# A change to a kernel

A Trainium2 kernel in raw Bass. Each change is traced through the code before it is run; then its result is given, and at the end why.

## The inputs

From the reference program:

~~~python
D_MODEL = 1024
BATCH = 1
SEQ = 512
DEPTH = 4
N_MIXERS = 3
EPS = 1e-6
CHUNK = 128
A_WIDTH = 2 * D_MODEL
A_GROUPS = 8
A_GROUP_DIM = A_WIDTH // A_GROUPS
HEAD_DIM = 128
B_HEADS = D_MODEL // HEAD_DIM
B_PATTERNS = ((128, 1), (512, 4), (2048, 16))
N_B_GROUPS = len(B_PATTERNS)
B_WIDTH = B_HEADS * HEAD_DIM
B_IN_WIDTH = 3 * N_B_GROUPS * B_WIDTH + B_WIDTH
ROPE_DIM = HEAD_DIM // 4
ROPE_THETA = 500000.0
POOL_SIZES = (2, 4, 8, 16)
N_POOL = len(POOL_SIZES)
C_WIDTH = 2 * D_MODEL
C_GROUP = C_WIDTH // N_POOL
N_A = (DEPTH + 2) // 3
N_B = (DEPTH + 1) // 3
N_C = DEPTH // 3
DEPTH_2 = 2
GRID_W = 64
CTX_LEN = 256
N_LAYERS_A = (DEPTH_2 + 2) // N_MIXERS
N_LAYERS_B = (DEPTH_2 + 1) // N_MIXERS
N_LAYERS_C = DEPTH_2 // N_MIXERS
N_MOD = 6
HEAD_DIM_2 = 64
N_HEADS = D_MODEL // (2 * HEAD_DIM_2)
V_HEAD_DIM = 2 * HEAD_DIM_2
Q_BLOCK = 128
ROPE_THETA_2 = 10000.0
D_FF = 4 * D_MODEL
HYENA_EMB_DIM = 33
HYENA_FILTER_ORDER = 64
HYENA_SHORT_WIDTH = 3
CONV_WIDTH = 31
def setup_inputs(seed=0):
    out = dict(first_inputs(seed))
    for name, value in second_inputs(seed + 1).items():
        if name != "x":
            out[name + "_2"] = value
    return out
def setup_inputs(seed=0):
    import zlib
    import numpy as np
    out = dict(_drawn_inputs(seed))
    spreads = {}
    factors = {'b_q_gain': 7.577,
     'b_k_gain': 6.677,
     'norm_mix_pre_2': 3.272,
     'norm_mix_post_2': 4.014,
     'norm_mlp_pre_2': 3.641,
     'norm_mlp_post_2': 4.183,
     'attn_lambda_2': 8.0,
     'attn_subln_2': 7.015,
     'hy_b_in_2': 5.621,
     'hy_b_short_2': 6.767,
     'hy_filt_freq_2': 5.085,
     'hy_b_out_2': 8.0}
    for name, (base, spread) in spreads.items():
        noise = np.random.default_rng([zlib.crc32(name.encode()), seed]).standard_normal(out[name].shape)
        drawn = base * np.exp(spread * noise) if base else spread * noise
        out[name] = jnp.asarray(drawn.astype(out[name].dtype))
    for name, factor in factors.items():
        out[name] = (out[name] * factor).astype(out[name].dtype)
    return out
~~~

## The kernel

This version passes the check below. Parts that the changes do not touch are left out, as marked.

~~~python
from contextlib import ExitStack
import numpy as np
import concourse.bass as bass
from concourse import mybir
F32 = mybir.dt.float32
F32R = mybir.dt.float32r
BF16 = mybir.dt.bfloat16
ALU = mybir.AluOpType
ACT = mybir.ActivationFunctionType
AX = mybir.AxisListType
P = 128
S = 512
D = 1024
KD = D // P
TT = S // P
# ... lines 16 to 50 left out
class Signal:
    def __init__(self, sem, step, counted):
        self.sem, self.step, self.counted = sem, step, counted
        self.n, self.at = 0, {}
    def did(self, *event):
        self.n += self.step
        self.at[event] = self.n
        return self.sem, self.step
    def also(self, *event):
        self.at[event] = self.n
    def of(self, *event):
        return self.sem, (self.counted[event] if self.counted is not None else 1)
# ... lines 63 to 65 left out
    def then_inc(self, *a):
        return self
    def wait_ge(self, *a):
        return self
    def sem_inc(self, *a):
        return self
    def matmul(self, *a, **k):
        return self
# ... lines 74 to 89 left out
def panels_of(I):
    src, at = [], {}
    def add(w, k0, n0, *name):
        at[name] = len(src)
# ... lines 94 to 98 left out
        for half in range(2):
# ... lines 100 to 110 left out
    mixer_a("A0", 0)
# ... lines 112 to 136 left out
    mlp("M0", 0)
# ... lines 138 to 141 left out
    mlp("M1", 1)
    return src, at
def setting(nc, ctx, I):
    E = Env()
# ... lines 146 to 150 left out
    E.x = sb("x", [P, KD, S])
    E.Yh, E.Yl = phase(("Yh", [P, KD, S], F32R), ("Yl", [P, KD, S], F32R))
    _, E.hdX = phase(("overYl7", [P, 2 * KD - 1, S], F32), ("hdX", [64, S], F32))
    E.fY, = phase(("fY", [P, 2 * KD, S], F32))
    E.wtH, _, E.pwH = phase(("wtH", [P, TT, 512], F32), ("overY1", [P, TT, S], F32), ("pwH", [P, 4, S], F32))
    sb("overY", [P, 2 * KD, S])
    E.Wr, = phase(("Wr", [P, SLOTS, 2048], F32))
    E.Wl = sb("Wl", [P, SLOTS, 2048], F32R)
    E.Wh = sb("Wh", [P, SLOTS, 2048], F32R)
    E.ones, E.ident = sb("ones", [P, P]), sb("ident", [P, P])
    E.PK = sb("PK", [P, NCOL])
    E.mod = sb("mod", [P, 112])
    E.GC = sb("GC", [P, 2, 5, KD])
    E.sc2 = sb("sc2", [P, KD, 2])
    E.eps = sb("eps", [P, 2])
    E.acc = sb("acc", [P, S])
    E.rc = sb("rc", [P, 2, TT])
    E.rs = sb("rs", [P, 2, S])
    E.sq = sb("sq", [P, 2, S])
    E.tmp = sb("tmp", [P, 4, S])
    E.ps = [ctx.enter_context(nc.psum_tensor(f"ps{b}", [P, S], F32)) for b in range(4)]
    E.psx = ctx.enter_context(nc.psum_tensor("psx", [P, 4, S], F32))
    E.psf = E.psx[:].rearrange("p b n -> p (b n)")
    E.tmpf = E.tmp[:].rearrange("p b n -> p (b n)")
    E.kspec = nc.dram_tensor("kspec", (2, TT, P, D), F32).ap()
    sb("line", [P, 16])
    with ExitStack() as over:
        E.Ah, E.Al = sb("Ah", [P, KD, S], F32R, over), sb("Al", [P, KD, S], F32R, over)
        E.stage, E.rows = phase(("stage", [P, TT, D], F32), ("rows", [P, 4, P], F32))
        E.vA, E.wsT, E.bA, E.szA, E.modw, E.macc, E.ssA, E.vst = phase(
            ("vA", [P, TT, AW], F32), ("wsT", [P, 8, P], F32), ("bA", [P, 8, P], F32), ("szA", [P, 2, S], F32),
            ("modw", [P, 2, 2, 512], F32), ("macc", [P, 512], F32), ("ssA", [P, 16], F32), ("vst", [P, 2, S], F32))
        E.QB, E.KB, E.VB, E.maskB, E.PB, E.ropeB, E.stB = phase(
            ("QB", [P, 3, 2, S], F32), ("KB", [P, 3, 2, S], F32), ("VB", [P, 3, TT, 256], F32),
            ("maskB", [P, 27 * P], BF16), ("PB", [P, 2304], F32), ("ropeB", [32, 2, S], F32),
            ("stB", [P, TT, 4], F32))
        E.xcC, E.s0C, E.s1C, E.Ch, E.Cl, E.szC, E.cntC = phase(
            ("xcC", [P, 2, S + 16], F32), ("s0C", [P, S + 16], F32), ("s1C", [P, S + 16], F32),
            ("Ch", [P, 4, S], F32R), ("Cl", [P, 4, S], F32R), ("szC", [P, 4, S], F32), ("cntC", [P, 4, S], F32))
        (E.QD1, E.KD1, E.VD1, E.QD0, E.KD0, E.VD0, E.Uh, E.Ul, E.PD, E.ropeD, E.stD, E.colF) = phase(
            ("QD1", [P, 2, S], F32), ("KD1", [P, 2, NK], F32), ("VD1", [P, TT + CT, 256], F32),
            ("QD0", [P, 2, S], F32), ("KD0", [P, 2, NK], F32), ("VD0", [P, TT + CT, 256], F32),
            ("Uh", [P, KD, CTX], F32R), ("Ul", [P, KD, CTX], F32R), ("PD", [P, 2, NK], F32),
            ("ropeD", [P, 2, S], F32), ("stD", [P, 24], F32), ("colF", [P, 16], F32))
        E.cst, E.xctx, E.csq, E.zF, E.kF, E.aF, E.hdF, E.w1F, E.w2F = phase(
            ("cst", [P, CT, D], F32), ("xctx", [P, KD, CTX], F32), ("csq", [P, 4, CTX], F32), ("zF", [33, S], F32),
            ("kF", [64, S], F32), ("aF", [64, S], F32), ("hdF", [64, 2, S], F32), ("w1F", [33, 64], F32), ("w2F", [64, 2, 64], F32))
        _, E.hsF, E.tabF = phase(("overD1", [P, 8, S], F32), ("hsF", [P, 2, 2, TT, 512], F32), ("tabF", [P, 2, TT, 256], F32))
        E.yt, = phase(("yt", [P, KD, S], F32))
        E.x0H, E.wH, _, E.uH = phase(("x0H", [P, KD, S], F32), ("wH", [P, KD, S], F32), ("over1", [P, 2, TT, 512], F32),
                                     ("uH", [P, 2, S + 2], F32))
    E.dlF, E.woF, E.decF, E.kcF = phase(("dlF", [P, D], F32), ("woF", [64, 2 * D], F32), ("decF", [P, 2, S], F32), ("kcF", [P, 2, 2, 512], F32))
    E.leave, = phase(("leave", [P, TT, D], F32))
    E.kS11, _, E.tabI, _, E.tabH, E.kS10, _, E.soH = phase(
        ("kS11", [P, 2, 2, 512], F32), ("overAh", [P, TT, S], F32), ("tabI", [P, 2, 2, 512], F32), ("over0", [P, TT + 2 * KD, S], F32),
        ("tabH", [P, 2, TT, 256], F32), ("kS10", [P, 2, 2, 512], F32), ("overu", [P, TT, 512], F32), ("soH", [P, 512], F32))
    _, E.sumH = phase(("over00", [P, 4 * KD + TT, S], F32), ("sumH", [P, 4, S], F32))
    E.kS0 = E.fY[:].rearrange("p (w h f) n -> p w h f n", w=2, h=2)[:, :, 1, :, :]
    E.p1D = E.rs[:].rearrange("p a n -> p (a n)")[:, 0:NK]
    E.wsr = E.vst[:].rearrange("p a n -> p (a n)").rearrange("p (g n) -> p g n", g=8)
    E.QD, E.KD, E.VD = (E.QD0, E.QD1), (E.KD0, E.KD1), (E.VD0, E.VD1)
    E.lamD = E.PD[:, 0, 0:256].rearrange("p (a n) -> p a n", a=4)
    E.panels, E.at = panels_of(I)
    E.I = I
# ... lines 215 to 229 left out
def shift(E, l, c, k, ctx=False):
# ... lines 231 to 233 left out
    E.signals = {n: Signal(s, step, counted and counted[n]) for n, (s, step) in sems.items()}
    E.T, E.X, E.HI, E.LO, E.A, E.V, E.G = (E.signals[n] for n in ("tile", "aux", "hi", "lo", "act", "dve", "pool"))
    E.RAW = [E.signals[f"raw{s}"] for s in range(SLOTS)]
    E.MODW = [E.signals["modw0"], E.signals["modw1"]]
    E.STK = [E.signals[f"stk{n}"] for n in range(4)]
# ... lines 239 to 256 left out
def pool_program(E, pool):
    A, V, G, HI, LO, X = E.A, E.V, E.G, E.HI, E.LO, E.X
    x, tmp = E.x, E.tmp
# ... lines 260 to 270 left out
    def norm(L, hi, lo, cols=S):
        for k in range(1, KD, 2):
            pool.wait_ge(*A.of("nh", L, k))
            pool.tensor_tensor(lo[:, k, :], tmp[:, k % 4, 0:cols], hi[:, k, :].bitcast(F32), ALU.subtract).then_inc(*G.did("h", L, k))
# ... lines 275 to 284 left out
        for half in range(2):
# ... lines 286 to 326 left out
    def post(L, half=None):
# ... lines 328 to 331 left out
        if half is not None:
# ... lines 333 to 342 left out
    def attention():
        norm("D", E.Ah, E.Al)
        norm("U", E.Uh, E.Ul, CTX)
# ... lines 346 to 348 left out
        for half in range(2):
# ... lines 350 to 356 left out
    def mlp(L, half=None):
        norm(L, E.Ah, E.Al)
        for iq in range(4):
            for n in range(4):
                ahead(L, "i", iq, n)
                if L == "M0" and iq + n == 0:
# ... lines 363 to 384 left out
            pool.tensor_tensor(t, sums[:, 3, :], ks, ALU.mult).then_inc(*G.did("H", "mr", half, fi))
            pool.tensor_tensor(mi, sums[:, 2, :], ks, ALU.mult).then_inc(*G.did())
            pool.tensor_tensor(u, sums[:, 3, :], kc, ALU.mult).then_inc(*G.did("H", "mi", half, fi))
# ... lines 388 to 390 left out
            pool.tensor_tensor(mi, mi, u, ALU.add).then_inc(*G.did("H", "mirror", half, fi))
# ... lines 392 to 406 left out
    mixer_a("A0")
    G.also("end", "A0")
    mixer_b()
    G.also("end", "B")
    mixer_c()
    G.also("end", "C")
    mixer_a("A3")
    G.also("end", "A3")
    attention()
    G.also("end", "D")
    mlp("M0", 1)
    G.also("end", "M0")
    hyena()
# ... lines 420 to 426 stand in the diff
    def into(b):
        if b in emptied:
            pe.wait_ge(*emptied[b])
    def begin(*name):
        pe.wait_ge(*LO.of(E.at[name]))
        return E.at[name]
    def used(p):
        T.also("used", p)
    def mm3(o, ah, al, bh, bl, first, last):
        pe.matmul(o, ah, bh, start=first, stop=False)
# ... lines 437 to 440 left out
    def tile_f(p, n, hi, lo, b, event, emptied_by, ready=None, kt=KD, cols=S):
        into(b)
        for k in range(kt):
            if ready:
                pe.wait_ge(*ready(k))
            m = mm3(bank[b][:, 0:cols], part(E.Wh, p, k, n * P, n * P + P, kt), part(E.Wl, p, k, n * P, n * P + P, kt),
                    hi[:, k, :], lo[:, k, :], k == 0, k == kt - 1)
        m.then_inc(*T.did(*event))
        emptied[b] = emptied_by
    def tile_t(p, pair, hi, lo, b, event, emptied_by, ready=None):
        into(b)
# ... lines 452 to 457 left out
        m.then_inc(*T.did(*event))
        emptied[b] = emptied_by
    def first_f(L, p, banks, events, emptied_by):
        for b in banks:
            into(b)
        for k in range(KD):
# ... lines 464 to 468 left out
            for f, b in enumerate(banks):
                m = pe.matmul(bank[b], part(E.Wh, p, k, f * P, f * P + P, KD), Al[:, k, :], start=False, stop=(k == KD - 1))
                if k == KD - 1:
                    m.then_inc(*T.did(*events[f]))
                    emptied[b] = emptied_by[f]
    def first_t(L, p):
        for t in range(TT):
            into(t)
        for k in range(KD):
            pe.wait_ge(*A.of("nh", L, k))
            for t in range(TT):
                for W in (E.Wh, E.Wl):
                    pe.matmul(bank[t][:, 0:256], Ah[:, k, t * P:(t + 1) * P], part(W, p, k, 0, 256, KD), start=(k == 0 and W is E.Wh), stop=False)
# ... lines 482 to 486 left out
        for t in range(TT):
            emptied[t] = V.of(L, "v", 0, t // 2)
# ... lines 489 to 492 left out
    def awake(n):
        into(5)
        for _ in range(n):
            pe.matmul(bank[5][:, 0:P], ident[:], ones[:], start=True, stop=True)
    def rms_sum(src, o, event, cols=S):
        for t in range(cols // P):
            m = pe.matmul(o[:, t:t + 1], src[:, t * P:(t + 1) * P], ones[:, 0:1], start=True, stop=True)
        m.then_inc(*X.did(*event))
    def rms_spread(o, event):
        for t in range(TT):
            m = pe.matmul(o[:, t * P:(t + 1) * P], rc[:, 0, t:t + 1].to_broadcast([P, P]), ident[:], start=True, stop=True)
        m.then_inc(*X.did(*event))
    def norm_sums(L, before):
        into(6)
        awake(10)
        pe.wait_ge(*V.of("acc", before))
        rms_sum(E.acc, psx[:, 2, :], ("rsum", L))
        emptied[6] = A.of("rsq", L)
        into(7)
        awake(3)
        pe.wait_ge(*V.of("rinv", L))
# ... lines 514 to 521 stand in the diff
                context(n)
            p = begin(L, "o", half, n)
            for f in range(2):
                c = 2 * n + f
                tile_f(p, f, Yh, Yl, c % 4, (L, "o", half, c), V.of(L, "o", half, c), y_ready(L, half) if c < 2 else None)
            used(p)
    def preamble():
        pe.wait_ge(*E.signals["ld_x"].of(TT - 1))
        pe.wait_ge(*E.signals["ld_ident"].of())
        pe.wait_ge(*V.of("ones"))
        for k in range(KD):
            b = k % 4
            into(b)
            for t in range(TT):
                m = pe.transpose(bank[b][:, t * P:(t + 1) * P], E.stage[:, t, k * P:(k + 1) * P], ident[:])
            m.then_inc(*X.did("x_t", k))
            emptied[b] = V.of("x", k)
            if k:
                pe.wait_ge(*A.of("xsq", k - 1))
                square_sum(k - 1, ("xss", k - 1))
        pe.wait_ge(*A.of("xsq", KD - 1))
        square_sum(KD - 1, ("summed", "A0"))
        emptied[6] = A.of("rsq", "A0")
        pe.wait_ge(*E.signals["ld_rows"].of(sum(len(p) for p in PACKS) - 1))
        off = 0
        for n, p in enumerate(PACKS):
            r = sum(c for _, c in p)
            m = pe.transpose(psx[:, 0, off:off + r], E.rows[0:r, n, :], ident[0:r, 0:r])
# ... lines 550 to 556 stand in the diff
        def mod_sum(nb):
            whos = (0, 1) if j == 0 and nb < 4 else (0,)
            if nb == 0:
                into(5)
            for who in whos:
                pe.wait_ge(*V.of("mac", L, nb, who))
                t = E.szA[:, 0, :] if who else E.macc[:]
                for r in range(4):
                    c = nb * 4 + 64 * who + r
                    m = pe.matmul(psx[:, 1, c:c + 1], t[:, r * P:(r + 1) * P], ones[:, 0:1], start=True, stop=True)
                m.then_inc(*X.did("modsum", L, nb, who))
# ... lines 568 to 578 left out
        for g in range(8):
            b = 2 + g // 4
            into(4 + b)
            m = pe.transpose(psx[:, b, (g % 4) * P:(g % 4) * P + P], E.wsr[:, g, :], ident[:])
            if g % 4 == 3:
                m.then_inc(*X.did(L, "wsT", g // 4))
                emptied[4 + b] = V.of(L, "wsT", g // 4)
        for half in range(2):
            for q in range(4 * half, 4 * half + 4):
# ... lines 588 to 593 left out
                for f in range(2):
                    into(4 + 2 * f)
# ... lines 596 to 599 left out
                    emptied[4 + 2 * f] = V.of(L, "mixr", q, f)
# ... lines 601 to 605 left out
            if half:
                T.also("h_end", L)
                emptied[5] = V.of("mod", L)
            out(L, half)
    def mixer_b():
        QB, KB, VB, PB = E.QB, E.KB, E.VB, E.PB
        turn = (7, 2, 3)
        norm_sums("B", "A0")
        def ssq(i, t):
            r = t % 2
            into(6 + r)
            pe.wait_ge(*A.of("B", "sq", i, t))
            pe.matmul(psx[:, 2 + r, :], ones[:], sq[:, r, :], start=True, stop=True).then_inc(*X.did("B", "ssq", i, t))
            emptied[6 + r] = A.of("B", "sqrt", i, t)
        def scores(i, u):
            hh, j = B_UNITS[u]
            for b in (4, 5, 6):
                into(b)
# ... lines 624 to 632 left out
            for pos, g, t, c in runs:
                m = pe.matmul(psf[:, pos * P:(pos + c) * P], QB[:, g, hh, j * P:(j + 1) * P], KB[:, g, hh, t * P:(t + c) * P],
                              start=True, stop=True)
            m.then_inc(*X.did("B", "s", i, u))
            for b in (4, 5, 6):
                emptied[b] = V.of("B", "sc", i, u)
        def flip(i, n):
# ... lines 640 to 642 left out
            into(b)
            pe.wait_ge(*V.of("B", "pn", i, u))
            for r in range(w):
                m = pe.transpose(bank[b][:, r * P:(r + 1) * P], PB[:, po + r * P:po + (r + 1) * P], ident[:])
            m.then_inc(*X.did("B", "flip", i, n))
            X.also("B", "flipped", i, u)
            emptied[b] = (A if n % 2 else V).of("B", "fe", i, n)
        def values(i, n):
# ... lines 651 to 653 left out
            if q0 == 0 and u % TT == 0:
                into(hh)
# ... lines 656 to 661 left out
            if q0 + 4 >= len(bl) and u % TT == TT - 1:
                emptied[hh] = V.of("B", "yz", i, hh)
# ... lines 664 to 725 left out
    def context(n):
# ... lines 727 to 729 left out
        if n < 3:
            into(7)
# ... lines 732 to 735 left out
            emptied[7] = V.of("F", "a", n)
        if n < 2:
            for pair in (2 * n, 2 * n + 1):
                b = 4 + 2 * (pair % 2)
                into(b)
                for k in (2 * pair, 2 * pair + 1):
                    for t in range(CT):
                        m = pe.transpose(bank[b][:, k % 2 * CTX + t * P:k % 2 * CTX + (t + 1) * P], E.cst[:, t, k * P:(k + 1) * P], ident[:])
                m.then_inc(*X.did("U", "ct", pair))
                emptied[b] = V.of("U", "cx", pair)
        if n in (1, 2):
            if n == 1:
                into(5)
            for k in range(4 * n - 4, 4 * n):
                pe.wait_ge(*A.of("U", "csq", k))
                pe.matmul(psx[:, 1, 0:CTX], ones[:], E.csq[:, k % 4, :], start=(k == 0), stop=(k == KD - 1)).then_inc(
                    *X.did(*(("U", "css", k) if k < KD - 1 else ("summed", "U"))))
            emptied[5] = A.of("rsq", "U")
    def beside(half, n, e):
# ... lines 755 to 761 stand in the diff
                pe.wait_ge(*E.signals["ld_t"].of(1))
        into(b)
        for k in (2 * e, 2 * e + 1):
            m = pe.matmul(bank[b], E.tabF[:, w, k, fi * P:(fi + 1) * P], E.hsF[:, half, w, k, :], start=(k == 2 * e), stop=(k == 2 * e + 1))
        m.then_inc(*X.did("F", "k", half, fi, w, e))
        emptied[b] = A.of("F", "odd" if e else "even", half, fi, w)
    def post(L, last, half=None):
        beside(half, 0, 0)
        into(7)
        if half is None:
            awake(10)
        pe.wait_ge(*V.of("acc", L))
        rms_sum(E.acc, psx[:, 3, :], ("rsum2", L))
        if half is None:
            awake(3)
        pe.wait_ge(*V.of("rinv2", L))
        rms_spread(psx[:, 3, :], ("spread2", L))
        emptied[7] = V.of("pt", L, 6)
        if last:
            return
        beside(half, 0, 1)
        beside(half, 1, 0)
        into(6)
        for k in range(KD):
            pe.wait_ge(*A.of("psq", L, k))
# ... lines 787 to 795 stand in the diff
        def tile(i, s):
            b = d_bank(i, s)
            if s < 2:
                p = begin("D", "q", i)
                tile_f(p, s, Ah, Al, b, ("D", "q", i, s), A.of("D", "q", i, s))
                if s == 1:
                    used(p)
            elif s in (2, 4):
                f = s // 2 - 1
                p = begin("D", "k", i)
                tile_f(p, f, Ah, Al, b, ("D", "kl", i, f), A.of("D", "kl", i, f))
                if f and i:
                    used(p)
            elif s == 3:
                p = begin("D", "k", i)
                into(b)
                for f in range(2):
                    for k in range(KD):
                        if i + f == 0:
                            pe.wait_ge(*h_ready("U")(k))
# ... lines 816 to 818 left out
                emptied[b] = V.of("D", "kc", i)
# ... lines 820 to 825 left out
                tile_t(p, pair, hi, lo, b, ("D", "v", i, u), V.of("D", "v", i, u))
                if u == 2:
                    used(p)
        def scores(g):
            i, h, j = g // 8, g // TT % 2, g % TT
            for b in (4, 5, 6, 7):
                into(b)
# ... lines 833 to 835 left out
            for k0, k1 in ((0, S), (S, NK)):
                for r in range(2):
                    m = pe.matmul(psf[:, 2 * S * r + k0:2 * S * r + k1], q[64 * r:64 * r + 64, h, j * P:(j + 1) * P], k[64 * r:64 * r + 64, h, k0:k1], start=True, stop=True)
                    if k0:
                        m.then_inc(*X.did("D", "s", g))
            emptied[4] = emptied[5] = A.of("D", "exp", g, 0)
            emptied[6] = emptied[7] = A.of("D", "exp", g, 1)
        def flip(g):
            into(0)
            pe.wait_ge(*V.of("D", "cmb", g))
            for t in range(4):
                m = pe.transpose(bank[0][:, t * P:(t + 1) * P], E.PD[:, g % 2, t * P:(t + 1) * P], ident[:])
            m.then_inc(*X.did("D", "f0", g))
            emptied[0] = A.of("D", "e0", g)
            into(1)
            for t in range(2):
                m = pe.transpose(bank[1][:, t * P:(t + 1) * P], E.PD[:, g % 2, (4 + t) * P:(5 + t) * P], ident[:])
            m.then_inc(*X.did("D", "f1", g))
            emptied[1] = V.of("D", "e1", g)
        def values(g):
            i, h, j = g // 8, g // TT % 2, g % TT
            c = 2 * (g % 2)
            if j == 0:
                into(2)
            if g % 8 == 0:
                pe.wait_ge(*V.of("D", "v", i, 2))
            for t in range(6):
# ... lines 863 to 866 left out
                m = pe.matmul(bank[2][:, j * P:(j + 1) * P], E.VD[i % 2][:, t, h * P:(h + 1) * P], tmpf[:, c * S + t * P:c * S + (t + 1) * P],
                              start=(t == 0), stop=(t == 5))
            m.then_inc(*X.did("D", "pv", g))
            emptied[2] = A.of("D", "hc", g // TT)
        def sums(h):
            b = 6 if h == D_HEADS - 1 else 0
            pe.wait_ge(*A.of("D", "hc", h))
            into(b)
            rms_sum(sq[:, 0, :], bank[b], ("D", "rs", h))
            emptied[b] = A.of("D", "rq", h)
        def spread(h):
            b = 6 if h == D_HEADS - 1 else 0
            into(b)
            pe.wait_ge(*V.of("D", "ri", h))
            rms_spread(bank[b], ("D", "sp", h))
            emptied[b] = V.of("D", "yn", h)
        def first_out(p, heads):
            for k in heads:
                pe.wait_ge(*y_ready("D", 0)(k))
                for c in range(2):
                    if k == 0:
                        into(c)
                    m = mm3(bank[c], part(E.Wh, p, k, c * P, c * P + P, KD), part(E.Wl, p, k, c * P, c * P + P, KD), Yh[:, k, :], Yl[:, k, :],
                            k == 0, k == KD - 1)
                    if k == KD - 1:
                        m.then_inc(*T.did("D", "o", 0, c))
                        emptied[c] = V.of("D", "o", 0, c)
        def filt(half, t, r):
# ... lines 895 to 899 left out
            into(3)
            pe.matmul(bank[3], lhs, E.woF[:, r * D + c0:r * D + c0 + 512], start=True, stop=True).then_inc(*X.did("F", "w", half, t, r))
            emptied[3] = V.of("F", "m2" if r else "m1", half, t)
        def step(n, f):
# ... lines 904 to 915 left out
            if n >= 6 and (n - 3) % TT == 3:
                spread((n - 3) // TT)
# ... lines 918 to 926 left out
            if n == 23:
                T.also("h_end", "D")
            step(n, FILTER_AT.get(n))
        p = begin("D", "o", 0, 0)
        first_out(p, range(3))
        sums(D_HEADS - 1)
        first_out(p, range(3, 5))
        spread(D_HEADS - 1)
        first_out(p, range(5, KD))
        used(p)
# ... lines 937 to 946 stand in the diff
                if iq + n == 0:
                    first_f(L, p, (0, 1), [(L, "i", 0, c) for c in range(2)], [A.of(L, "relu", 0, c) for c in range(2)])
                    used(p)
                    continue
                for f in range(2):
                    c = 2 * n + f
                    tile_f(p, f, Ah, Al, c % 4, (L, "i", iq, c), A.of(L, "relu", iq, c))
                used(p)
            if iq == 3:
                T.also("h_end", L)
# ... lines 957 to 965 stand in the diff
                b = 4 + k
                into(b)
                pe.wait_ge(*V.of("H", "w", 4 * half + k))
                w = E.wH[:, 4 * half + k, :].rearrange("p (i e) -> p e i", e=2)
                for t in range(TT):
                    m = pe.transpose(bank[b][:, t * P:(t + 1) * P], w[:, t // 2, t % 2 * P:(t % 2 + 1) * P], ident[:])
                m.then_inc(*X.did("H", "t", half, k))
                emptied[b] = V.of("H", "wt", half, k)
        def forward(half, fi, b0):
            if half + fi == 0:
# ... lines 976 to 978 left out
            for w in range(2):
                for e in range(2):
                    b = b0 + 2 * w + e
                    into(b)
                    for k in (2 * e, 2 * e + 1):
                        m = pe.matmul(bank[b], E.tabH[:, w, k, fi * P:(fi + 1) * P], wt[:, k, :], start=(k == 2 * e), stop=(k == 2 * e + 1))
                    emptied[b] = V.of("H", "pre" if e else "ys", half, fi)
            m.then_inc(*X.did("H", "f", half, fi))
        def back(half, n, b):
            into(b)
# ... lines 989 to 994 left out
            emptied[b] = V.of("H", "y", 0, 4 * half + n)
# ... lines 996 to 1002 left out
                    tile_f(p, f, Ah, Al, (nb + f) % 4, ("H", "i", m, part_, f), A.of("H", "u", m, part_, f))
# ... lines 1004 to 1026 left out
    def output():
        for q in range(2):
            pe.wait_ge(*V.of("px", "M1", 4 * q + 2))
            pe.wait_ge(*G.of("px", "M1", 4 * q + 3))
            for t in range(TT):
                b = (4, 5, 6, 3, 0, 1, 2, 7)[4 * q + t]
                into(b)
                for k in range(4):
                    m = pe.transpose(bank[b][:, k * P:(k + 1) * P], x[:, 4 * q + k, t * P:(t + 1) * P], ident[:])
# ... lines 1036 to 1040 left out
    mixer_a("A0", 0, None)
    end("A0")
# ... lines 1043 to 1050 left out
    mlp("M0", False, 1)
    end("M0")
    hyena()
    mlp("M1", True)
    output()
def act_program(E, act):
    T, X, A, V, G, HI, RAW, MODW, STK = E.T, E.X, E.A, E.V, E.G, E.HI, E.RAW, E.MODW, E.STK
    x, tmp, tmpf, sq, rc, rs, psx, psf, ps, eps, acc = E.x, E.tmp, E.tmpf, E.sq, E.rc, E.rs, E.psx, E.psf, E.ps, E.eps, E.acc
# ... lines 1059 to 1067 left out
            split(p)
    def gate(before):
        act.wait_ge(*T.of("end", before))
        act.wait_ge(*X.of("end", before))
        act.wait_ge(*V.of("end", before))
        act.wait_ge(*G.of("end", before))
    def inverse(o, n_feat, done, event):
        act.wait_ge(*X.of(*done))
        act.activation(rc[:, 0, 0:TT], o[:, 0:TT], ACT.Sqrt, bias=eps[:, 0:1], scale=1.0 / n_feat).then_inc(*A.did(*event))
    def root(L, summed, cols=S):
        act.wait_ge(*X.of("summed", summed))
# ... lines 1079 to 1091 stand in the diff
            if bias and k % 2:
                act.activation(hi[:, k, :], t, ACT.Identity, bias=bias(k)).then_inc(*A.did("nh0", L, k))
                act.activation(t, t, ACT.Identity, bias=bias(k)).then_inc(*A.did("nh", L, k))
            elif bias:
                act.activation(hi[:, k, :], t, ACT.Identity, bias=bias(k)).then_inc(*A.did("nh", L, k))
            else:
                act.activation(hi[:, k, :], t, ACT.Copy).then_inc(*A.did("nh", L, k))
        if half is not None:
            halves(half, 3)
    def out(L, half, squares, src, before):
        for n in range(4):
            beside = L == "A3" and half
            if beside and n < 2:
                context(n)
            if n == 3 and squares and not beside:
                act.activation(rc[:, 1, 0:1], eps[:, 0:1], ACT.Sqrt).then_inc(*A.did())
            if squares:
                for f in range(2):
# ... lines 1110 to 1113 left out
                    act.activation(sq[:, c % 2, :], src[:, c, :], ACT.Square).then_inc(*A.did(L, "osq", c))
                    if beside and f == 0 and n < 3:
# ... lines 1116 to 1118 left out
            if beside and n == 2:
                root("U", "U", CTX)
    def context(n):
        for k in range(4 * n, 4 * n + 4):
            act.wait_ge(*V.of("U", "cx", k // 2))
            if n:
                act.wait_ge(*X.of("U", "css", k - 4))
            act.activation(E.csq[:, k % 4, :], E.xctx[:, k, :], ACT.Square).then_inc(*A.did("U", "csq", k))
    def preamble():
        act.dma_start(E.ident[:], I["k_ident"]).then_inc(*E.signals["ld_ident"].did())
# ... lines 1129 to 1131 left out
            for name, cnt in p:
                act.dma_start(E.rows[r:r + cnt, n, :], flat_rows(I[name])).then_inc(*E.signals["ld_rows"].did(c))
                r += cnt
                c += 1
        act.wait_ge(*V.of("eps"))
        act.activation(rc[:, 1, 0:1], eps[:, 0:1], ACT.Sqrt).then_inc(*A.did())
        for k in range(KD):
            act.wait_ge(*V.of("x", k))
            if k >= 2:
                act.wait_ge(*X.of("xss", k - 2))
# ... lines 1142 to 1148 stand in the diff
        act.activation(E.sc2[:, :, 0], E.PK[:, COL["c_2"]:COL["c_2"] + KD], ACT.Silu).then_inc(*A.did())
        act.activation(E.sc2[:, :, 1], E.PK[:, COL["c_ctx_2"]:COL["c_ctx_2"] + KD], ACT.Silu).then_inc(*A.did("sc2"))
    def mixer_a(L, j, before, y_before):
        ssA = E.ssA
        if before:
            gate(before)
        else:
            act.wait_ge(*X.of("PK"))
        act.dma_start(E.wsr, I["a_w_s"][j].rearrange("g i j -> i g j")).then_inc(*E.signals["ld_a"].did(L, "ws"))
        act.dma_start(E.bA[:].rearrange("p g n -> p (g n)"),
                      I["a_b_s"][j].rearrange("g i -> (g i)").partition_broadcast(P)).then_inc(*E.signals["ld_a"].did(L, "bs"))
        norm(L, E.Ah, before, summed=None if before else L)
# ... lines 1161 to 1167 left out
        for n in range(8):
# ... lines 1169 to 1173 left out
            for u in range(2):
# ... lines 1175 to 1178 left out
                for jj in range(2):
# ... lines 1180 to 1182 left out
                    act.activation(sq[:, jj, 0:256], ps[b][:, jj * 256:(jj + 1) * 256] if n else ps[b + jj][:, 0:256], ACT.Square,
# ... lines 1184 to 1219 left out
    def mixer_b():
# ... lines 1221 to 1225 left out
        gate("A0")
# ... lines 1227 to 1229 left out
        norm("B", E.Ah, "A0", summed=None)
        def sqrt(i, t):
# ... lines 1232 to 1235 left out
            act.activation(rs[:, r, :], psx[:, 2 + r, :], ACT.Sqrt, bias=eps[:, 0:1], scale=1.0 / P).then_inc(*A.did("B", "sqrt", i, t))
# ... lines 1237 to 1242 left out
        def gates(i, f):
            act.wait_ge(*T.of("B", "z", i, f))
            act.wait_ge(*X.of("B", "ssq", i, 10 + f))
            act.activation(sq[:, f, :], ps[2 + f][:], ACT.Silu).then_inc(*A.did("B", "z", i, f))
        for i in range(4):
            t = 0
            for g in range(3):
                for qk in range(2):
                    for f in range(2):
# ... lines 1252 to 1259 left out
                        act.activation(sq[:, t % 2, :], ps[b][:], ACT.Square).then_inc(*A.did("B", "sq", i, t))
# ... lines 1261 to 1276 left out
            for n in range(len(B_GROUPS) + 2):
# ... lines 1278 to 1289 left out
                if whole is not None and whole % TT == TT - 1:
# ... lines 1291 to 1298 left out
    def y(i, hh):
        act.wait_ge(*V.of("B", "yz", i, hh))
        if i + hh == 0:
            act.wait_ge(*T.of("A0", "o", 1, 7))
        act.activation(Yh[:, 2 * i + hh, :], rs[:, hh, :], ACT.Copy).then_inc(*A.did("B", "yh", i, hh))
    def mixer_c():
# ... lines 1305 to 1307 left out
        norm("C", E.Ah, "B", summed=None)
# ... lines 1309 to 1348 left out
        act.dma_start(colF[0:64, 2:3], I["hy_filt_b2_2"][0, 1].rearrange("(p a) -> p a", a=1)).then_inc(*LDF.did(5))
        act.dma_start(colF[0:64, 3:4], I["hy_filt_freq_2"][0].rearrange("(p a) -> p a", a=1)).then_inc(*LDF.did(6))
        act.dma_start(colF[:, 4:9], I["k_tcol"]).then_inc(*LDF.did(7))
    def post(L, last, half=None):
        inverse(psx[:, 3, :], D, ("rsum2", L), ("rsq2", L))
        A.also("post_in", L)
        if last:
            return
        for i, k in enumerate(POST_ORDER):
            act.wait_ge(*(G if k % 2 else V).of("px", L, k))
# ... lines 1359 to 1370 stand in the diff
            act.activation(spectrum(E, n)[:, 1 + e, :], psx[:, b - 4, :] if b >= 4 else ps[b][:], ACT.Copy).then_inc(*A.did("F", o, half, fi, w))
    def keep(half, pair):
        for n in (2 * pair, 2 * pair + 1):
            fi, w = BESIDE[n]
            act.wait_ge(*G.of("F", "kc", half, fi, w))
            act.dma_start(E.kspec[w].rearrange("(r f) p n -> f p r n", r=2)[fi, :, :, half * 512:half * 512 + 512],
                          spectrum(E, n)[:, 0:2, :]).then_inc(*STK[half + 2 * pair].did(n))
    def attention():
        PD, stD, p1D = E.PD, E.stD, E.p1D
        gate("A3")
        act.activation(E.hdX[:], E.hdF[:, 0, :], ACT.Copy).then_inc(*A.did("F", "hdx"))
        norm("D", E.Ah, "A3", lambda k: shift(E, 0, 0, k), None)
        norm("U", E.Uh, None, lambda k: shift(E, 0, 0, k, True), None, CTX)
# ... lines 1384 to 1402 left out
        def exp(g, r):
# ... lines 1404 to 1410 left out
            act.activation(p1D if r else PD[:, g % 2, :], psf[:, 2 * S * r:2 * S * r + NK], ACT.Exp, bias=stD[:, o + 2 + r:o + 3 + r], scale=0.125,
# ... lines 1412 to 1423 left out
        for n in range(D_UNITS + 3):
# ... lines 1425 to 1440 left out
            if 1 <= n <= D_UNITS and (n - 1) % TT == 3:
# ... lines 1442 to 1445 left out
                act.activation(sq[:, 0, :], ps[2][:], ACT.Square).then_inc(*A.did("D", "hs", h))
                act.activation(acc[:], ps[2][:], ACT.Copy).then_inc(*A.did("D", "hc", h))
            if n >= 5 and (n - 2) % TT == 3:
                h = (n - 2) // TT
                inverse(psx[:, 2, :] if h == D_HEADS - 1 else ps[0][:], P, ("D", "rs", h), ("D", "rq", h))
# ... lines 1451 to 1459 left out
    def mlp(L, l, summed, last, half=None):
        if L == "M0":
# ... lines 1462 to 1464 left out
        norm(L, E.Ah, {"M0": "D", "M1": "H"}[L], lambda k: shift(E, l, 3, k), summed, half=0 if L == "M0" else None)
        ahead(L, "i", 0, 0)
        for iq in range(4):
            for n in range(4):
                for c in (2 * n, 2 * n + 1):
# ... lines 1470 to 1480 left out
                    if c == 0:
                        act.wait_ge(*T.of(*((L, "o", iq - 1, 7) if iq else ({"M0": "D", "M1": "H"}[L], "o", 0, 7))))
                    if L == "M0" and iq == 0 and c in (2, 5):
                        act.wait_ge(*STK[2 * (c // 4)].of(1 + 2 * (c // 4)))
                    act.activation(Yh[:, c, :], tmp[:, b, :], ACT.Copy).then_inc(*A.did(L, "yh", iq, c))
                if L == "M0" and iq + n == 0:
# ... lines 1487 to 1489 left out
                if L == "M0" and iq == 0 and n == 1:
# ... lines 1491 to 1493 left out
    def hyena():
        LDH = E.signals["ld_h"]
        gate("M0")
        norm("H", E.Ah, "M0", lambda k: shift(E, 1, 0, k), "M0+", half=1)
# ... lines 1498 to 1568 left out
    mixer_a("A0", 0, None, None)
    A.also("end", "A0")
# ... lines 1571 to 1578 left out
    mlp("M0", 0, "D+", False, 1)
    A.also("end", "M0")
    hyena()
    A.also("end", "H")
    mlp("M1", 1, "H+", True)
    A.also("end", "M1")
    output()
def dve_program(E, dve):
    T, X, A, V, G, MODW = E.T, E.X, E.A, E.V, E.G, E.MODW
    x, tmp, sq, rc, rs, psx, psf, ps, eps, acc, mod, GC, yt = (
        E.x, E.tmp, E.sq, E.rc, E.rs, E.psx, E.psf, E.ps, E.eps, E.acc, E.mod, E.GC, E.yt)
    Yh, Yl = E.Yh, E.Yl
    def gate(before):
        dve.wait_ge(*T.of("end", before))
        dve.wait_ge(*X.of("end", before))
        dve.wait_ge(*A.of("end", before))
        dve.wait_ge(*G.of("end", before))
    def pinned():
        dve.sem_inc(E.pins, 1)
    def inverse(asked, event):
        dve.wait_ge(*A.of(*asked))
        dve.reciprocal(rc[:, 0, 0:TT], rc[:, 0, 0:TT]).then_inc(*V.did(*event))
    def root(L, cols=S):
        r = rs[:, 0, 0:cols]
# ... lines 1603 to 1616 stand in the diff
            if bias:
                dve.scalar_tensor_tensor(lo[:, k, :], tmp[:, k % 4, 0:cols], bias(k), hi[:, k, :].bitcast(F32), ALU.add, ALU.subtract).then_inc(*V.did("h", L, k))
            else:
                dve.tensor_tensor(lo[:, k, :], tmp[:, k % 4, 0:cols], hi[:, k, :].bitcast(F32), ALU.subtract).then_inc(*V.did("h", L, k))
        for k in range(KD):
            if k >= 4 and k % 2:
                dve.wait_ge(*G.of("h", L, k - 4))
            dve.scalar_tensor_tensor(tmp[:, k % 4, 0:cols], src[:, k, :], gain(k), r, ALU.mult, ALU.mult).then_inc(*V.did("nt", L, k))
            if k % 2:
                low(k - 1)
# ... lines 1627 to 1639 left out
    def square(L, c):
        dve.wait_ge(*A.of(L, "osq", c))
        dve.wait_ge(*(V.of("acc1", L, c - 1) if c else V.of("acc0", L)))
        dve.tensor_tensor(acc[:], acc[:], sq[:, c % 2, :], ALU.add).then_inc(*V.did("acc1", L, c))
# ... lines 1644 to 1661 left out
    def low(src, k, hi_done, event):
        dve.wait_ge(*hi_done)
        dve.tensor_tensor(Yl[:, k, :], src, Yh[:, k, :].bitcast(F32), ALU.subtract).then_inc(*V.did(*event))
    def rope(q, cs, spare, event):
# ... lines 1666 to 1670 left out
        dve.tensor_tensor(q, q, cs[:, 0, :], ALU.mult).then_inc(*V.did(*event))
        return t
    def preamble():
        dve.memset(E.ones[:], 1.0).then_inc(*V.did("ones"))
# ... lines 1675 to 1680 left out
    def mixer_a(L, j, layer, before):
# ... lines 1682 to 1730 left out
        for half in range(2):
            for q in range(4 * half, 4 * half + 4):
                for f in range(2):
                    dve.wait_ge(*(X.of(L, "mix", q - 1, f) if q else X.of(L, "wsT", 1)))
                    dve.tensor_tensor(vst[:, f, :].rearrange("p (t n) -> p t n", t=TT), vA[:, :, q * 256 + f * P:q * 256 + f * P + P],
                                      rv.rearrange("p (t a) -> p t a", a=1).to_broadcast([P, TT, P]), ALU.mult).then_inc(*V.did(L, "vs", q, f))
                for kp in range(4):
                    mod_use(q + 4, kp)
                for f in range(2):
# ... lines 1740 to 1743 left out
                    dve.scalar_tensor_tensor(y.rearrange("p (t n) -> p t n", t=TT), psx[:, 2 * f, :].rearrange("p (t n) -> p t n", t=TT),
                                             pk(E, "a_v_gain", j * 16 + q * 2 + f), bA[:, q:q + 1, :].to_broadcast([P, TT, P]),
# ... lines 1746 to 1767 left out
    def mixer_b():
# ... lines 1769 to 1772 left out
        gate("A0")
# ... lines 1774 to 1778 left out
        def rest(i, t):
# ... lines 1780 to 1782 left out
            dve.reciprocal(rs[:, r, :], rs[:, r, :]).then_inc(*V.did())
# ... lines 1784 to 1787 left out
            dve.scalar_tensor_tensor(dst, tmp[:, t % 3, :], pk(E, "b_k_gain" if qk else "b_q_gain", g), rs[:, r, :],
# ... lines 1789 to 1797 left out
        def scores(i, u):
# ... lines 1799 to 1804 left out
            dve.tensor_tensor_reduce(PB[:, po:po + w], psf[:, 0:w], maskB[:, B_MASK_AT[j]:B_MASK_AT[j] + w], 1.0, 10 * NEG,
# ... lines 1806 to 1815 left out
        def y(i, hh):
            dve.wait_ge(*A.of("B", "z", i, hh))
            dve.tensor_tensor(rs[:, hh, :], ps[hh][:], sq[:, hh, :], ALU.mult).then_inc(*V.did("B", "yz", i, hh))
            low(rs[:, hh, :], 2 * i + hh, A.of("B", "yh", i, hh), ("B", "y", 0, 2 * i + hh))
        for i in range(4):
# ... lines 1821 to 1832 left out
            for n in range(len(B_GROUPS) + 2):
# ... lines 1834 to 1845 left out
                if whole is not None and whole % TT == TT - 1:
# ... lines 1847 to 1901 left out
    def context(c):
# ... lines 1903 to 1905 left out
        if n < 2:
            for pair in (2 * n, 2 * n + 1):
                dve.wait_ge(*X.of("U", "ct", pair))
                dve.tensor_copy(E.xctx[:, 2 * pair:2 * pair + 2, :].rearrange("p k n -> p (k n)"), psx[:, 2 * (pair % 2), :]).then_inc(*V.did("U", "cx", pair))
# ... lines 1910 to 1924 left out
        else:
            root("U", CTX)
    def post(L, which):
        l = 1 if L in ("H", "M1") else 0
        inverse(("rsq2", L), ("rinv2", L))
# ... lines 1930 to 1941 left out
    def attention():
# ... lines 1943 to 1947 left out
        norm("U", lambda k: GC[:, 0, 4, k:k + 1], E.Uh, E.Ul, False, E.xctx, CTX, lambda k: shift(E, 0, 0, k, True))
# ... lines 1949 to 1956 left out
        dve.wait_ge(*G.of("h", "U", 7))
        def turned(q, done, *event):
            dve.wait_ge(*done)
            dve.wait_ge(*V.now())
            t = rope(q, ropeD, sq[:, 1, :], ())
            dve.wait_ge(*V.now())
            dve.tensor_tensor(q, q, t, ALU.add).then_inc(*V.did(*event))
# ... lines 1964 to 1979 left out
        def maxima(g):
            o = 8 * (g % 2)
            dve.wait_ge(*X.of("D", "s", g))
            dve.tensor_reduce(stD[:, o:o + 2], psf.rearrange("p (a n) -> p a n", a=2)[:, :, 0:NK], AX.X, ALU.max).then_inc(*V.did())
# ... lines 1984 to 2015 left out
        for n in range(D_UNITS + 3):
# ... lines 2017 to 2036 left out
            if n >= 5 and (n - 2) % TT == 3:
                h = (n - 2) // TT
                inverse(("D", "rq", h), ("D", "ri", h))
# ... lines 2040 to 2048 left out
    def mlp(L, l, summed, before):
        norm(L, lambda k: GC[:, l, 2, k:k + 1], E.Ah, E.Al, bias=lambda k: shift(E, l, 3, k))
        for iq in range(4):
            for c in range(8):
# ... lines 2053 to 2055 left out
                if L == "M0" and iq == 0 and c in (2, 5):
# ... lines 2057 to 2062 left out
    def hyena():
        uH, x0H, wH, pwH = E.uH, E.x0H, E.wH, E.pwH
        gate("M0")
# ... lines 2066 to 2085 left out
        def product(half, fi, banks):
# ... lines 2087 to 2091 left out
            i, t = sq[:, 1, :], rs[:, 0, :]
# ... lines 2093 to 2169 left out
    mixer_a("A0", 0, 0, None)
    V.also("end", "A0")
# ... lines 2172 to 2179 left out
    mlp("M0", 0, "D+", "D")
    V.also("end", "M0")
    hyena()
    V.also("end", "H")
    mlp("M1", 1, "H+", "H")
    V.also("end", "M1")
# ... lines 2186 to 2268 left out
~~~

## The check

Each version is built for the chip and then run in the instruction-level simulator with its race detector on. The run must end, and the outputs must be finite and agree with the reference within bounds. A version can fail by a data race, a semaphore race, a deadlock, NaN or inf, wrong values, a read of memory that it has not written, or a refusal by the build. The simulator fills memory that was never written with NaN and refuses most reads of bytes that still belong to an earlier tile. The race detector takes semaphore waits and drains, with what follows from them, as order. Queue order serves between TensorE's matmuls and transposes, except in the row-tile case below; on another engine it does not order a compute instruction's write after an earlier compute instruction's read, whatever the distance. It also counts as data races, when nothing orders them, two engines on one PSUM bank and 32-partition quadrant, reads included; two matmuls from different row tiles of one tiling mode into one bank and quadrant; and two Pool instructions in which different Q7 cores both read or both write the same 16 partitions, the cores being counted from each operand's start partition. A wait on an engine's compute instruction covers its earlier compute instructions. Most reads of SBUF or PSUM bytes last written under another tensor's name are refused, padding included.

## Change 1, to the kernel above

~~~diff
--- before.py
+++ after.py
@@ -420,7 +420,7 @@
     mlp("M1")
 def pe_program(E, pe):
     T, X, A, V, G, LO = E.T, E.X, E.A, E.V, E.G, E.LO
-    x, tmp, tmpf, sq, rc, ones, ident, psx, psf = E.x, E.tmp, E.tmpf, E.sq, E.rc, E.ones, E.ident, E.psx, E.psf
+    x, tmp, tmpf, sq, rc, rs, ones, ident, psx, psf = E.x, E.tmp, E.tmpf, E.sq, E.rc, E.rs, E.ones, E.ident, E.psx, E.psf
     Ah, Al, Yh, Yl = E.Ah, E.Al, E.Yh, E.Yl
     bank = [E.ps[b][:] for b in range(4)] + [psx[:, b, :] for b in range(4)]
     emptied = {}
@@ -514,8 +514,17 @@
         rms_spread(psx[:, 3, :], ("spread", L))
         emptied[7] = V.of("nt", L, 7)
         awake(7)
-    def square_sum(k, event, cols=S):
-        pe.matmul(psx[:, 2, 0:cols], ones[:], sq[:, k % 2, 0:cols], start=(k == 0), stop=(k == KD - 1)).then_inc(*X.did(*event))
+    def square_sum(k, event):
+        for q in range(TT):
+            m = pe.matmul(psx[32 * q:32 * q + 32, 2, 0:P], ones[:, 0:32], sq[:, k % 2, q * P:(q + 1) * P], start=(k == 0), stop=(k == KD - 1))
+        m.then_inc(*X.did(*event))
+    def root_spread(L):
+        into(7)
+        pe.wait_ge(*V.of("rinv", L))
+        for q in range(TT):
+            m = pe.matmul(psx[:, 3, q * P:(q + 1) * P], ident[:, 32 * q:32 * q + 1].to_broadcast([P, P]), rs[:, 0, 0:P], start=True, stop=True)
+        m.then_inc(*X.did("spread", L))
+        emptied[7] = V.of("nt", L, 7)
     def out(L, half, done=0):
         for n in range(done, 4):
             if L == "A3" and half:
@@ -550,7 +559,9 @@
             off += r
         m.then_inc(*X.did("PK"))
         emptied[4] = V.of("PK")
-        awake(24)
+        awake(4)
+        root_spread("A0")
+        awake(8)
     def mixer_a(L, j, before):
         if before:
             norm_sums(L, before)
@@ -755,7 +766,7 @@
         if half is None:
             return
         fi, w = BESIDE[n]
-        b = ((4, 5), (2, 3), (4, 5), (6, 7))[n][e]
+        b = ((4, 5), (2, 3))[n % 2][e]
         if n + e == 0:
             pe.wait_ge(*G.of("F", "hs", half, TT - 1))
             if half == 0:
@@ -787,9 +798,17 @@
             square_sum(k, ("pss", L, k) if k < KD - 1 else ("summed", L + "+"))
             if k == 2:
                 beside(half, 1, 1)
+            if k in (4, 5):
+                beside(half, 2, k - 4)
         emptied[6] = A.of("rsq", {"D": "M0", "M0": "H", "H": "M1"}[L])
+    def lead(L, half):
         if half is None:
-            awake(24)
+            awake(4)
+        beside(half, 3, 0)
+        root_spread(L)
+        beside(half, 3, 1)
+        if half is None:
+            awake(6)
     def attention():
         norm_sums("D", "A3")
         hd = E.hdX[:].rearrange("p (i e) -> p e i", e=2)
@@ -937,10 +956,7 @@
         out("D", 0, 1)
         post("D", False, 0)
     def mlp(L, last, half=None):
-        if L == "M0":
-            for n in (2, 3):
-                for e in range(2):
-                    beside(0, n, e)
+        lead(L, 0 if L == "M0" else None)
         for iq in range(4):
             for n in range(4):
                 p = begin(L, "i", iq, n)
@@ -957,9 +973,7 @@
             out(L, iq)
         post(L, last, half)
     def hyena():
-        for n in (2, 3):
-            for e in range(2):
-                beside(1, n, e)
+        lead("H", 1)
         wt = E.wtH
         def turned(half):
             for k in range(TT):
@@ -1079,13 +1093,11 @@
         act.activation(rs[:, 0, 0:cols], psx[:, 1 if L == "U" else 2, 0:cols], ACT.Sqrt, bias=eps[:, 0:1], scale=1.0 / D).then_inc(*A.did("rsq", L))
     def norm(L, hi, free, bias=None, summed=True, cols=S, half=None):
         if summed and L != "A0":
-            root(L, summed)
+            root(L, summed, P)
         elif not summed and L != "U":
             inverse(psx[:, 2, :], D, ("rsum", L), ("rsq", L))
         if free:
             act.wait_ge(*T.of("h_end", free))
-        if half is not None:
-            halves(half, 2)
         for k in range(KD):
             t = tmp[:, k % 4, 0:cols]
             act.wait_ge(*V.of("nt", L, k))
@@ -1142,7 +1154,7 @@
             act.activation(sq[:, k % 2, :], x[:, k, :], ACT.Square).then_inc(*A.did("xsq", k))
             if k == 1:
                 split(0)
-        root("A0", "A0")
+        root("A0", "A0", P)
         split(1)
     def condition():
         act.wait_ge(*V.of("PK"))
@@ -1359,12 +1371,12 @@
             if i >= 2:
                 act.wait_ge(*X.of("pss", L, i - 2))
             act.activation(sq[:, i % 2, :], x[:, k, :], ACT.Square).then_inc(*A.did("psq", L, i))
-            if half is not None and i in (1, 4):
+            if half is not None and i in (1, 4, 6):
                 halves(half, i // 3)
     def halves(half, n):
         fi, w = BESIDE[n]
         for e, o in ((0, "even"), (1, "odd")):
-            b = ((4, 5), (2, 3), (4, 5), (6, 7))[n][e]
+            b = ((4, 5), (2, 3))[n % 2][e]
             act.wait_ge(*X.of("F", "k", half, fi, w, e))
             if n + e == 0:
                 act.wait_ge(*T.of("M0" if half else "D", "o", 3 if half else 0, 7))
@@ -1603,14 +1615,15 @@
         dve.wait_ge(*A.of("rsq", L))
         dve.reciprocal(r, r).then_inc(*V.did("rinv", L))
     def norm(L, gain, hi, lo, summed=True, src=x, cols=S, bias=None):
-        if summed or L == "U":
+        if L == "U":
             r = rs[:, 0, 0:cols]
-            if summed:
-                root(L)
             dve.wait_ge(*V.of("rinv", L))
         else:
             r = psx[:, 3, 0:cols]
-            inverse(("rsq", L), ("rinv", L))
+            if summed:
+                root(L, P)
+            else:
+                inverse(("rsq", L), ("rinv", L))
             dve.wait_ge(*X.of("spread", L))
         def low(k):
             dve.wait_ge(*A.of("nh", L, k))
~~~

### Trace

1. Hunks in order.
 - `pe_program` names `rs`.
 - `square_sum` becomes four matmuls into bank 6 (`psx[32q:32q+32, 2, 0:128]`). New `root_spread` writes bank 7 from `ident` and `rs[:, 0, 0:128]`.
 - The preamble gets `awake(4)`, `root_spread("A0")`, `awake(8)`.
 - `beside` banks become (4,5) for n=0,2 and (2,3) for n=1,3.
 - PE `post` issues n=2 at k=4,5. New `lead` issues n=3 around the spread.
 - `mlp` and `hyena` call `lead`.
 - ACT `norm` calls `root(..., P)` and drops `halves(half, 2)`. Its preamble root is `P` wide.
 - ACT `post` calls `halves` at i=1,4,6, with banks matching `beside`.
 - DVE `norm` reads `psx[:, 3, :]` for every L except U.

2. `square_sum` shape. For q=0 the stationary operand is `ones[:, 0:32]` (K=128, M=32) and the moving operand is `sq[:, k%2, 0:128]`. The output is partitions 0-31, columns 0-127. For q=3 it is tokens 384-511 into partitions 96-127. The Trainium skill's tiling section makes the output's start partition the column tile, at 0/32/64/96, so each is legal. All 128 partitions of `psx[:, 2, 0:128]` get written.

3. Does `start=True` of one q destroy another's sum? The PSUM page gives the zero region as bank x written quadrants. At k=0 each q clears only its own quadrant, and k=1..7 accumulate there. All four use 128 rows, so there are no different row tiles. The only increment is on q=3; MATMULs complete in program order, so it covers q=0..2 and frees `sq[:, k%2, :]` for ACT's `X.of("pss", L, i - 2)`. Closed.

4. Values. ACT computes `rs[:, 0, 0:P]` from `psx[:, 2, 0:P]`, with `scale=1.0 / D`. Row 32q+r then holds the root for token 128q+n, the same for every r. DVE takes the reciprocal in place over P columns. `root_spread` at q uses `ident[:, 32q:32q+1].to_broadcast([P, P])`, so each output row m is sum_p ident[p,32q]*rs[p,n] = rs[32q,n], placed in columns 128q..128q+127. That is the reciprocal root for each token on all partitions, matching `r = psx[:, 3, 0:cols]`. Is every `rs` partition finite, since zero times NaN is NaN? Step 2 shows all 128 are written.

5. Legality of the new operands. Both matmul inputs are F32 SBUF and begin at partition 0. In DVE `norm`, `src` is `x` in SBUF, the gain is a scalar, and `r` is the only PSUM tensor input, so the one-PSUM-input rule holds.

6. A0 startup: can PE's wait for `V.of("rinv", "A0")` form a cycle? PE has already issued `("summed", "A0")` and `X.did("PK")`. ACT's `root("A0", "A0", P)` needs only the former. DVE's `root` needs `rsq`. The DVE lines between its preamble and the A0 norm are left out; the printed PE order puts the mod sums in `mixer_a`, later. No printed line closes a loop. `into(7)` finds no earlier entry, since preamble transposes use banks 0-3 and 4. `awake` uses bank 5, emptied or unused. Afterwards `emptied[7] = V.of("nt", L, 7)` guards the `wsT` transposes, which call `into(4 + b)`.

7. `post`, D with half 0. PE order: (0,0), rsum2, spread2, (0,1), (1,0), then k=0..7. ACT order: psq 0, psq 1, halves 0, psq 2, 3, 4, halves 1, psq 5, 6, halves 2, psq 7.
 - k=2: `beside(half, 1, 1)` after psq 2. Halves 1 needs it and comes after psq 4.
 - k=4: `beside(half, 2, 0)` calls `into(4)`, waiting for `("F", "even")` of n=0, issued after psq 1. Closed.
 - k=5: `into(5)` waits for odd of n=0, likewise done.
 - Halves 2 follows psq 6 and needs X from k=5, which needs psq 5 only.
 - k=7 needs psq 7, which ACT issues after halves 2 and pss 5.
 No cycle. The index `i // 3` gives 0, 1, 2 for 1, 4, 6.

8. `lead("M0", 0)`. `beside(0, 3, 0)` calls `into(2)`: even of n=1, done in halves 1. `root_spread` calls `into(7)`, with `V.of("pt", L, 6)` from `post`, then waits rinv. ACT's rsq needs only `("summed", "D+")`, and DVE's rinv only rsq. `beside(0, 3, 1)` uses bank 3, guarded by odd of n=1. ACT runs `halves(half, 3)` after nh 7; PE reaches that X event without needing any nh. Then `first_f` uses banks 0,1, and the tile with c=2 waits through `emptied[2]` for even of n=3. Closed.

9. `lead("H", 1)` is the same with half 1: `T.of("M0", "o", 3, 7)` is awaited at n=0. `lead("M1", None)`: `beside` returns at `if half is None` before using `BESIDE`, and the inner `beside(None, 2, ...)` in `post` does too. Each of A0, M0, H, M1 gets one `("spread", L)`; the others get it from `norm_sums`. U keeps `rs` and its context root with CTX columns.

10. Bank collisions. During a norm DVE reads bank 7 for every k. The old n=3 products went to bank 7 and would collide, but they now use 2,3. Does ACT read the right ones? `halves` has the same `[n % 2]`, and `ps[b][:]` serves b<4. The next writer of bank 7 in hyena, `turned`, calls `into(b)`, which waits nt 7. Bank 6 is read by rsq only after summed.

11. Does an earlier `halves(half, 2)` overwrite live SBUF? `spectrum(E, n)` is left out. Its write precedes root and the `h_end` wait now. The wait at n=0 is on T for the last output tile, which is later than `h_end` on PE, so that protection remains. If n=2 shared slots with n=0, a wait on Pool or a store would be needed. The guards at `c in (2, 5)`, with `STK[0].of(1)` and `STK[2].of(3)`, fit separate regions for the pairs. The layout stays unseen; the printed lines show no conflict.

12. New PE read of `rs`: who writes it next? DVE waits `X.of("spread", L)` before the first nt, and ACT waits nt before nh. Later printed writers in ACT and DVE therefore follow the PE read. The write before it is ordered by `V.of("rinv", L)`.

13. Operands of n=2,3: `tabF` and `hsF` are awaited at n=0 for the half, and `beside` only moves earlier or stays before the first `mlp` matmul. The X and A event counts come from the counted run, so moved increments renumber consistently.

14. Weighing: no fault was found. The riskiest new access is PE's reading of `rs[:, 0, 0:P]` into bank 7 while DVE and ACT take turns on it; `pe.wait_ge(*V.of("rinv", L))`, `into(7)` and `dve.wait_ge(*X.of("spread", L))` close it. What remains open is the unseen `spectrum` layout and Pool scratch. The forecast is that the version passes.

Verdict before the run: it passes the check (chance of passing: 87 in 100).

### Result

The version passed the check. It also gave the right result on a Trainium2 chip.

## Why change 1 passed

A near version failed with a data race:

~~~text
PsumBankConflict: PSUM bank conflict (core 0): PE WRITE(psx) and the earlier PE WRITE(psx) both use PSUM bank 7, partitions 0-31, and nothing orders them: the earlier instruction is PE instruction #73 and engine PE is only synchronized with PE instructions through #68. PSUM collision: two Tensor Engine matmuls from different row tiles (stationary operands at SBUF partitions 0 and 32, tiling mode 32x128) write the same PSUM bank quadrant (partitions 0-127 and 0-127) without ordering. The PE array runs different row tiles of one tiling mode concurrently; on trn2 this is NRT error 1004 (PSUM_COLLISION) at 4 or more fp32 columns per matmul and silently wrong sums at 1-2 columns.
[cut]
~~~

From that version to this one:

~~~diff
--- before.py
+++ after.py
@@ -523,6 +523,5 @@
         pe.wait_ge(*V.of("rinv", L))
         for q in range(TT):
-            m = pe.matmul(psx[:, 3, q * P:(q + 1) * P], ident[32 * q:32 * q + 32, 32 * q:32 * q + 1].to_broadcast([32, P]), rs[32 * q:32 * q + 32, 0, 0:P],
-                          start=True, stop=True)
+            m = pe.matmul(psx[:, 3, q * P:(q + 1) * P], ident[:, 32 * q:32 * q + 1].to_broadcast([P, P]), rs[:, 0, 0:P], start=True, stop=True)
         m.then_inc(*X.did("spread", L))
         emptied[7] = V.of("nt", L, 7)
@@ -794,5 +793,4 @@
         beside(half, 0, 1)
         beside(half, 1, 0)
-        after = {"D": "M0", "M0": "H", "H": "M1"}[L]
         into(6)
         for k in range(KD):
@@ -803,14 +801,13 @@
             if k in (4, 5):
                 beside(half, 2, k - 4)
-        emptied[6] = A.of("rsq", after)
+        emptied[6] = A.of("rsq", {"D": "M0", "M0": "H", "H": "M1"}[L])
+    def lead(L, half):
         if half is None:
             awake(4)
-        else:
-            beside(half, 3, 0)
-        root_spread(after)
+        beside(half, 3, 0)
+        root_spread(L)
+        beside(half, 3, 1)
         if half is None:
             awake(6)
-        else:
-            beside(half, 3, 1)
     def attention():
         norm_sums("D", "A3")
@@ -960,4 +957,5 @@
         post("D", False, 0)
     def mlp(L, last, half=None):
+        lead(L, 0 if L == "M0" else None)
         for iq in range(4):
             for n in range(4):
@@ -976,4 +974,5 @@
         post(L, last, half)
     def hyena():
+        lead("H", 1)
         wt = E.wtH
         def turned(half):
~~~

The riskiest place is `root_spread`, whose four matmuls all write bank 7, `psx[:, 3, ...]`, back to back with no wait between them. In this version each uses `ident[:, 32 * q:32 * q + 1].to_broadcast([P, P])` and `rs[:, 0, 0:P]`, so both operands span partitions 0-127 and all four matmuls have one row position. TensorE queue order then suffices. The one-column selector picks row 32q and multiplies the other 127 by zero; they are finite because `square_sum` fills all four quadrants.

The near version sliced `ident[32 * q:32 * q + 32, ...]` and `rs[32 * q:32 * q + 32, 0, 0:P]`. Its q=0 and q=1 matmuls are the pair that fits the message: stationary operands at SBUF partitions 0 and 32, tiling mode 32x128, both writing bank 7 across partitions 0-127. Their column ranges differ, but the collision goes by bank and quadrant. The rule stands in the message, in the check's terms, and in the Trainium skill's PSUM page: different row tiles may not access one bank at once.

`square_sum` also tiles, but by columns: K is 128 and each q owns its own quadrant of bank 6, so neither the collision nor the `start=True` clearing crosses between q's.

The trace in hindsight. Step 5 decided it with "begin at partition 0", together with step 4's full-height operands; step 3 made the row-tile test only for `square_sum`, and no step applied it by name to `root_spread`. Step 10 is false in "The old n=3 products went to bank 7 and would collide": only e=1 used bank 7, and `beside` calls `into(b)`, which after `root_spread` waits for `V.of("nt", L, 7)`. With the old banks at the printed place, PE would wait for the norm's reads (not run). Step 6 rested on left-out DVE lines and step 11 on the left-out `spectrum`; the pass settles both doubts for the simulator.

To carry over. When a matmul group is cut into partition slices that write one PSUM bank, check the start partition of each stationary operand: different row tiles of one tiling mode in one bank and quadrant need ordering even at disjoint columns, while full-height operands, or column tiles in separate quadrants, do not.
